# A change to a kernel

A Trainium2 kernel in raw Bass. Each change is traced through the code before it is run; then its result is given, and at the end why.

## The inputs

From the reference program:

~~~python
D_MODEL = 1024
BATCH = 1
SEQ = 256
DEPTH = 2
HEAD_DIM = 64
ROPE_THETA = 10000.0
EPS = 1e-6
Q_BLOCK = 128
A_HEADS = 4
MOBA_BLOCK = 256
MOBA_TOPK = 3
B_HEADS = 8
B_KV_HEADS = 2
WINDOW = 128
C_HEADS = 4
C_HALF = HEAD_DIM // 2
N_BRANCH = 3
D_FF = 2816
CONV_W = 3
A_W = A_HEADS * HEAD_DIM
B_QW = B_HEADS * HEAD_DIM
B_KVW = B_KV_HEADS * HEAD_DIM
C_W = C_HEADS * HEAD_DIM
IN_SIZES = (A_W, A_W, A_W, B_QW, B_KVW, B_KVW, C_W, C_W, C_W, N_BRANCH * D_MODEL)
IN_COLS = sum(IN_SIZES)
SPLIT_POINTS = tuple(np.cumsum(IN_SIZES)[:-1].tolist())
DEPTH_2 = 4
N_MIXERS = 3
RET_HEADS = 4
RET_DK = D_MODEL // RET_HEADS
RET_DV = 2 * RET_DK
RET_CHUNK = 128
GN_EPS = 1e-5
LRU_WIDTH = (5 * D_MODEL) // 4
LRU_BLOCKS = 10
LRU_BLOCK_DIM = LRU_WIDTH // LRU_BLOCKS
CONV_WIDTH = 4
LRU_C = 8.0
MLA_HEADS = 8
MLA_NOPE = 128
MLA_ROPE = 64
MLA_V = 128
MLA_Q_RANK = 384
MLA_KV_RANK = 256
ATTN_BLOCK = 128
D_FF_2 = 4 * D_MODEL
ROPE_BASE = 10000.0
LN_EPS = 1e-5
RMS_EPS = 1e-6
def setup_inputs(seed=0):
    out = dict(first_inputs(seed))
    for name, value in second_inputs(seed + 1).items():
        if name != "x":
            out[name + "_2"] = value
    return out
def setup_inputs(seed=0):
    import zlib
    import numpy as np
    out = dict(_drawn_inputs(seed))
    spreads = {}
    factors = {'qn_a': 8.0,
     'kn_a': 8.0,
     'qn_b': 8.0,
     'kn_b': 8.0,
     'sinks': 7.847,
     'qn_c': 4.759,
     'kn_c': 4.295,
     'subln': 4.365,
     'mlp_norm': 3.463,
     'conv_b': 5.791,
     'ret_gn_g_2': 8.0,
     'lru_conv_b_2': 8.0,
     'lru_b_a_2': 8.0,
     'lru_b_x_2': 8.0,
     'mla_q_norm_2': 8.0,
     'mla_kv_norm_2': 8.0,
     'mla_w_uq_2': 3.663}
    for name, (base, spread) in spreads.items():
        noise = np.random.default_rng([zlib.crc32(name.encode()), seed]).standard_normal(out[name].shape)
        drawn = base * np.exp(spread * noise) if base else spread * noise
        out[name] = __import__('jax').numpy.asarray(drawn.astype(out[name].dtype))
    for name, factor in factors.items():
        out[name] = (out[name] * factor).astype(out[name].dtype)
    return out
~~~

## The kernel

This version passes the check below. Parts that the changes do not touch are left out, as marked.

~~~python
from contextlib import ExitStack
import numpy as np
import concourse.bass as bass
from concourse import mybir
ALU = mybir.AluOpType
ACT = mybir.ActivationFunctionType
F32 = mybir.dt.float32
F32R = mybir.dt.float32r
I32 = mybir.dt.int32
AX = mybir.AxisListType.X
P = 128
S = 256
TT = S // P
D = 1024
DT = D // P
DEPTH = 2
ROWS_DMAS = 5 * DEPTH
HD = 64
EPS = 1e-6
# ... lines 20 to 28 left out
FFT = FF // P
# ... lines 30 to 32 left out
MH, NOPE, ROPE, MV, QR, KVR = 8, 128, 64, 128, 384, 256
FF2 = 4096
NSLOT, SLOT = 5, 2048
AHEAD = 3
NBANK = 4
MAP = P + S
C_ID = 0
C_CAUSAL = C_ID + P
# ... lines 41 to 48 left out
PF_ATTN, PF_MLP, PF_CB, PF_CW = 0, 8, 16, 60
PF = 192
G_RET, G_LCW, G_LCB, G_BA, G_BX, G_LAM, G_QN, G_KN = 0, 32, 72, 82, 92, 102, 112, 115
G_ALL = 117
NORMS = 8
TAIL, HALVES = 3, 2
T_QA, T_KA, T_QB, T_KB, T_QC, T_KC, T_SUB = 0, 64, 128, 192, 256, 288, 320
# ... lines 56 to 60 left out
    causal = np.where(k <= q, 0.0, -1e30)
# ... lines 62 to 94 left out
        self.r, self.uses, self.fills, self.seq = r, uses, fills, seq
# ... lines 96 to 98 left out
        self.n, self.uses, self.fills = n, [0] * n, [0] * n
# ... lines 100 to 109 left out
def plan():
    slots, banks, tabs, his = Ring(NSLOT), Ring(NBANK), Ring(1), Ring(1)
    def rows(name, tt):
        for h in range(HALVES):
            banks.take(name, (tt, h))
            his.take(name, (tt, h))
    def bank(name, ns, hi=False):
        for n in ns:
            banks.take(name, n)
            if hi:
                his.take(name, n)
    def slot(name, ns, cols=SLOT, dmas=1):
        for n in ns:
            slots.take(name, n, weight=16 * dmas).cols = cols
# ... lines 124 to 249 left out
    for c in range(6, 10):
        slot("lw", [c])
        bank("lw", [c])
    for g in range(2):
        his.take("lru", g)
    slot("lwo", range(5))
    layer_norm(2)
# ... lines 257 to 288 stand in the diff
    layer_norm(5)
    retention(1)
    layer_norm(6)
    mlp(3)
    layer_norm(7)
    return slots, banks, tabs, his
def build(nc, I, out):
    slots, banks, tabs, his = plan()
    with ExitStack() as ctx:
# ... lines 298 to 302 left out
        wlo = [sb(f"slot_lo_{r}", SLOT, dt=F32R) for r in range(NSLOT)]
        whi = [sb(f"slot_hi_{r}", SLOT, dt=F32R) for r in range(NSLOT)]
        raw = [nc.alloc_sbuf_tensor_at(f"slot{r}", [P, SLOT], F32, offset=base + r * SLOT * 4) for r in range(NSLOT)]
# ... lines 306 to 311 left out
        parg = sb("parg", G_ALL)
# ... lines 313 to 317 left out
        arena = sb("arena", 17408)
        zeros = sb("zeros", 512, dt=mybir.dt.bfloat16)
        bank = [ctx.enter_context(nc.psum_tensor(f"bank{r}", [P, 512], F32)) for r in range(NBANK)]
        acc = ctx.enter_context(nc.psum_tensor("acc", [P, TT, D], F32))
        def area(at, *shape):
            n = int(np.prod(shape))
            a = arena[:, at:at + n]
            if len(shape) == 2:
                return a.rearrange("p (a b) -> p a b", b=shape[1])
            if len(shape) == 3:
                return a.rearrange("p (a b c) -> p a b c", b=shape[1], c=shape[2])
            return a
        ident = con[:, C_ID:C_ID + P]
        causal = con[:, C_CAUSAL:C_CAUSAL + MAP]
        band = con[:, C_BAND:C_BAND + MAP]
        cosr, sinr, cos4, sin4 = (trig[:, i, :] for i in range(4))
# ... lines 334 to 358 left out
        rg = area(10240, 16, S)
        rsd = area(14336, RH, MAP)
        lu, lr, li, la, lth, lgt = (area(i * 2560, LT, S) for i in range(6))
        lwa = area(15360, LT, P)
        lwx = tab[:, 0:LW].rearrange("p (n e) -> p n e", e=P)
        mc = area(0, TT, 640)
        mcn = area(1280, TT, 640)
# ... lines 366 to 372 stand in the diff
        mkn = area(11008, 8, S)
        mv = area(13056, TT, D)
        mtm = area(3072, 4, 512)
        y2 = xn
        def parts(i, at, j, jat, *shape):
            n = int(np.prod(shape))
            return [spl[k][:, c:c + n].rearrange("p (a b) -> p a b", b=shape[-1]) if len(shape) == 2 else
                    spl[k][:, c:c + n].rearrange("p (a b c) -> p a b c", b=shape[1], c=shape[2])
                    for k, c in ((i, at), (j, jat))]
        hT = parts(0, 0, 0, 2048, DT, S)
        yT1 = parts(1, 0, 1, 2048, DT, S)
        mrgs = parts(0, 0, 0, 2048, DT, S)
# ... lines 385 to 391 stand in the diff
        slot_full = [sem(f"slot_full{r}") for r in range(NSLOT)]
        slot_hi = [sem(f"slot_hi{r}") for r in range(NSLOT)]
        slot_lo = [sem(f"slot_lo{r}") for r in range(NSLOT)]
        slot_free = [sem(f"slot_free{r}") for r in range(NSLOT)]
        bank_full = [sem(f"bank_full{r}") for r in range(NBANK)]
        bank_read = [sem(f"bank_read{r}") for r in range(NBANK)]
# ... lines 398 to 403 left out
        V = {n: sem(n) for n in names}
        block = ctx.enter_context(nc.Block())
        def full(eng, u):
            eng.wait_ge(bank_full[u.r], u.uses + 1)
# ... lines 408 to 414 left out
            def ahead(self, u):
                self.upto(u.seq + AHEAD)
        def evacuated(eng, u):
            eng.wait_ge(bank_read[u.r], u.uses + 2)
        @block.sync
        def _(sp):
            def load(u, *moves):
                sp.wait_ge(slot_free[u.r], u.uses + 1)
                for dst, src in moves:
                    sp.dma_start(dst, src).then_inc(slot_full[u.r], 16)
            def columns(w, c, n=256, k=8):
# ... lines 426 to 431 stand in the diff
                    return (raw[r][:, :].rearrange("p (k n) -> p k n", n=D),
                            w[c:c + 2 * P, :].rearrange("(k p) n -> p k n", p=P))
                return at
            def put(u, what):
                load(u, what(u.r))
            def gain(half, name, L):
                sp.dma_start(tab[:, half * D:(half + 1) * D], I[name][L:L + 1].to_broadcast([P, D]))\
# ... lines 439 to 441 left out
            for L in range(DEPTH):
                def of(name):
                    return I[name][L]
                for i, c in enumerate((*CHUNKS, *range(9, 21))):
# ... lines 446 to 453 left out
                    if i == 5:
                        for at, n, name in ((T_QA, 64, "qn_a"), (T_KA, 64, "kn_a"), (T_QB, 64, "qn_b"), (T_KB, 64, "kn_b"),
# ... lines 456 to 458 left out
                            sp.dma_start(tokc[:, at:at + n], I[name][L:L + 1]
                                          .to_broadcast([P, n])).then_inc(V["tok_loaded"], 16)
# ... lines 461 to 502 left out
            def retention(n):
# ... lines 504 to 507 left out
                sp.wait_ge(V["tab_free"], u.uses + 1)
                sp.dma_start(tab[:, 0:RH * MAP], I["decay"]).then_inc(V["tab_full"], 16)
# ... lines 510 to 517 left out
            for c in range(5):
                put(slots["lw", c], columns(I["lru_w_in_2"][0], LW + c * 256))
                if c == 2:
                    sp.wait_ge(V["tab_free"], tabs["lg", 0].uses + 1)
# ... lines 522 to 526 left out
            for c in range(5):
                if c == 1:
                    layer_norm(2)
                put(slots["lwo", c], rows(I["lru_w_o_2"][0], c * 256))
            mlp(1)
            def part(u, per, at, w, c, n):
                k = w.shape[0] // P
# ... lines 534 to 542 stand in the diff
                c0, c1 = (2 * i) * (NOPE + ROPE), (2 * i + 1) * (NOPE + ROPE)
                load(u, part(u, 384, 0, w, c0, NOPE), part(u, 384, NOPE, w, c1, NOPE),
                     part(u, 384, 2 * NOPE, w, c0 + NOPE, ROPE), part(u, 384, 2 * NOPE + ROPE, w, c1 + NOPE, ROPE))
            for g in range(2):
                put(slots["mukv", g], columns(I["mla_w_ukv_2"][0], g * D, D, 2))
            for c in range(4):
                put(slots["mwo", c], rows(I["mla_w_o_2"][0], c * 256))
# ... lines 550 to 559 left out
        def _(pe):
            done = []
            def mm(o, w, m, start=True, stop=True, inc=None, transpose=False):
                if transpose:
                    i = nc.tensor.transpose(o, w, ident)
                else:
                    i = nc.tensor.matmul(o, w, m, start=start, stop=stop)
                if inc is not None:
                    i.then_inc(inc, 1)
                elif done:
                    i.then_inc(done.pop(0), 1)
            def product(o, ws, ms, start, stop, inc=None):
                for i, (a, b) in enumerate(((0, 0), (0, 1), (1, 0))):
                    mm(o, ws(a), ms(b), start and i == 0, stop and i == 2, inc if i == 2 else None)
            def freed(u):
                done.append(slot_free[u.r])
            def flush():
                while done:
                    pe.drain().then_inc(done.pop(0), 1)
            def wait(sem, value):
                flush()
                pe.wait_ge(sem, value)
            def arrived(u):
                pe.wait_ge(slot_lo[u.r], u.uses + 1)
# ... lines 584 to 587 left out
            def open_bank(u):
                pe.wait_ge(bank_read[u.r], u.uses + 1)
                return bank[u.r], bank_full[u.r]
            def token_rows(u, o, tt, end=None, fresh=()):
                w, n = wide(u.r), 256
                for k in range(DT):
                    if fresh and k % 4 == 0:
                        evacuated(pe, fresh[k // 4])
                    product(o[:, tt * n:(tt + 1) * n], lambda i: hT[i][:, k, tt * P:(tt + 1) * P],
                            lambda i: w[i][:, k, 0:n], k == 0, k == DT - 1, end if k == DT - 1 else None)
            def token_major(u, b):
                arrived(u)
                o, end = open_bank(b)
                for tt in range(TT):
                    token_rows(u, o, tt, end if tt == TT - 1 else None)
                freed(u)
            def rows_turned(name, src, tt, ready, count):
                flush()
                for h in range(HALVES):
                    pe.wait_ge(ready, count + HALVES * tt + h + 1)
                    o, end = open_bank(banks[name, (tt, h)])
                    for j in range(4):
# ... lines 610 to 616 stand in the diff
                        turned(1)
                    for i, (u, b) in enumerate(pairs):
                        if tt == 0:
                            arrived(u)
                            opened[i] = open_bank(b)
# ... lines 622 to 628 stand in the diff
                o, end = open_bank(b)
                for j in range(2):
                    for tt in range(TT):
                        mm(o[:, j * S + tt * P:j * S + (tt + 1) * P], back[:, i, tt, j * P:(j + 1) * P], None,
                           inc=end if (j, tt) == (1, 1) else None, transpose=True)
# ... lines 634 to 643 left out
            def transposes(b, src, f, nf=2):
                o, end = open_bank(b)
                for j in range(nf):
                    for tt in range(TT):
                        mm(o[:, j * S + tt * P:j * S + (tt + 1) * P], src[:, tt, (f + j) * P:(f + j + 1) * P], None,
                           inc=end if (j, tt) == (nf - 1, TT - 1) else None, transpose=True)
# ... lines 650 to 661 left out
            def tail(us, lhs, ready, turned):
                for tt in range(TT):
                    for i, u in enumerate(us):
                        last = i == TAIL - 1
# ... lines 666 to 672 left out
            def project(name, n, lhs, ready, turned):
                def of(c):
                    return lambda i: lhs[i][:, 2 * c:2 * c + 2, :]
                for c in range(n - TAIL):
                    ready(c)
                    accumulate(slots[name, c], of(c), c == 0)
                flush()
                tail([slots[name, c] for c in range(n - TAIL, n)], [of(c) for c in range(n - TAIL, n)],
                     lambda i: ready(n - TAIL + i), turned)
# ... lines 682 to 694 left out
            def in_sbuf(name, keys=range(4)):
                flush()
                for u in {banks[name, k].r: banks[name, k] for k in keys}.values():
                    evacuated(pe, u)
# ... lines 699 to 702 left out
            def softmax_scores(name, ms, pairs):
                for m in ms:
                    o, end = open_bank(banks[name, m])
                    ab = pairs(m)
                    for tt in range(TT):
                        c0, n = tt * P, (tt + 1) * P
                        for i, (q, k) in enumerate(ab):
                            mm(o[:, c0:c0 + n], q[:, tt * P:(tt + 1) * P], k[:, 0:n], i == 0, i == len(ab) - 1,
                               end if tt == 1 and i == len(ab) - 1 else None)
# ... lines 712 to 722 left out
            def ln_turned(n):
                return lambda tt: rows_turned(f"ln{n}", x, tt, V["ln_scaled"], 4 * n)
# ... lines 725 to 848 left out
            def retention(n):
# ... lines 850 to 860 left out
                wait(V["rot_out"], (8, 19)[n])
# ... lines 862 to 879 left out
                project(k + "wo", 8, ryT, lambda c: pe.wait_ge(V["ry_ready"], 8 * n + c + 1), ln_turned(6 if n else 0))
# ... lines 881 to 889 left out
            for f in range(LT):
                in_sbuf("lw", [f // 2])
                o, end = open_bank(banks["lg", f])
                mm(o[:, 0:S], lwa[:, f, :], lu[:, f, :])
                mm(o[:, S:2 * S], lwx[:, f, :], lu[:, f, :], inc=end)
            done.append(V["tab_free"])
            for c in range(6, 10):
# ... lines 897 to 970 stand in the diff
            flush()
        def col(a, n=1):
            return stat[:, a:a + n]
        def spread(a, *shape):
            n = len(shape)
            if n == 2:
                return a.rearrange("p (a o) -> p a o", o=1).to_broadcast([P, *shape])
# ... lines 978 to 983 left out
        BN, MV, LVAR, LSTD, LR = 444, 480, 488, 490, 492
        C_SSQ, C_VAR, C_STD, C_R = 496, 500, 504, 508
        PROD, JUNK, LSUM, LNEG, LSSQ = 512, 576, 820, 822, 824
        LEPS = 826
        SM = 580
        def sm(g, k, tt=None, j=None):
            a = SM + (g * 6 + k) * 8
            if tt is None:
                return col(a, 8)
            return col(a + tt * 4 + j) if j is not None else col(a + tt * 4, 4)
# ... lines 994 to 1007 left out
        def turned_heads(tts, c, nh, n, cc, ss, tm):
            v, o0, o1 = head_rows(qk, c, nh, n), head_rows(tm[0], 0, nh, n), head_rows(tm[1], 0, nh, n)
            def table(a, b, e):
                return con[:, a:a + TT * n].rearrange("p (t o n) -> p t o n", o=1, n=n)[:, :, :, b:e]\
                    .to_broadcast([P, TT, nh, e - b])
# ... lines 1013 to 1021 left out
        def _(act):
            A = nc.scalar.activation
            def copy(o, i, u, func=ACT.Copy, **kw):
                return A(o, i, func, **kw).then_inc(bank_read[u.r], 1)
# ... lines 1026 to 1078 left out
            def hi_part(name, k, o):
                u = banks[name, k]
                full(act, u)
                k = k if isinstance(k, int) else k[1]
                A(o[0][:, 2 * k:2 * k + 2, :], bank[u.r][:, :].rearrange("p (a s) -> p a s", s=S), ACT.Copy)\
                    .then_inc(V["hi_out"], 1)
# ... lines 1085 to 1115 left out
                def turned(js, g):
                    for i, j in enumerate(js):
                        u = banks[f"pt{L}", j]
                        full(act, u)
                        copy(pt1[:, g % 2, i, :], bank[u.r][:, 0:MAP], u)
# ... lines 1121 to 1182 left out
            def copies(name, k, dst, func=ACT.Copy):
                u = banks[name, k]
                full(act, u)
                copy(dst, bank[u.r][:, :].rearrange("p (a s) -> p a s", s=dst.shape[-1]), u, func=func)
# ... lines 1187 to 1212 left out
            def project(name, n):
                for c in range(n - 1):
                    weights.ahead(slots[name, c])
# ... lines 1216 to 1251 left out
            for c in range(5):
# ... lines 1253 to 1255 left out
                for j in range(2):
                    f = 2 * c + j
                    i = A(lu[:, f, :], bank[u.r][:, j * S:(j + 1) * S], ACT.Identity,
                          scale=parg[:, G_LCW + 30 + f:G_LCW + 31 + f], bias=parg[:, G_LCB + f:G_LCB + f + 1])
# ... lines 1260 to 1268 left out
            for g in range(2):
                fs = slice(5 * g, 5 * g + 5)
# ... lines 1271 to 1273 left out
                act.drain()
                A(lr[:, fs, :], la[:, fs, :], ACT.Square).then_inc(V["lru_exp"], 1)
                weights.ahead(slots["lw", 7 + g])
            for g in range(2):
                fs = slice(5 * g, 5 * g + 5)
                act.wait_ge(V["lru_ratio"], g + 1)
                A(lth[:, fs, :], lth[:, fs, :], ACT.Sqrt).then_inc(V["lru_root"], 1)
# ... lines 1281 to 1283 left out
            for g in range(2):
                fs = slice(5 * g, 5 * g + 5)
                act.wait_ge(V["lru_product"], g + 1)
                A(lyT[0][:, fs, :], lr[:, fs, :], ACT.Copy).then_inc(V["hi_out"], 1)
            project("lwo", 5)
            layer_norm(2)
            weights.ahead(slots["lwo", 4])
# ... lines 1291 to 1331 stand in the diff
            layer_norm(5)
            weights.ahead(slots["w2_2", 16])
            retention(1)
            layer_norm(6)
# ... lines 1336 to 1339 left out
        def _(dve):
            T, TS, TTO = nc.vector.tensor_copy, nc.vector.tensor_scalar, nc.vector.tensor_tensor
            STT, RED = nc.vector.scalar_tensor_tensor, nc.vector.tensor_reduce
            def d():
                dve.drain()
            def split(u):
                dve.wait_ge(slot_hi[u.r], u.uses + 1)
# ... lines 1347 to 1349 left out
            def lo_part(name, k, o):
                u = banks[name, k]
                dve.wait_ge(V["hi_out"], his[name, k].uses + 1)
                k = k if isinstance(k, int) else k[1]
                TTO(o[1][:, 2 * k:2 * k + 2, :], bank[u.r][:, :].rearrange("p (a s) -> p a s", s=S),
                    f32(o[0][:, 2 * k:2 * k + 2, :]), ALU.subtract).then_inc(bank_read[u.r], 1)
            nc.vector.memset(col(LEPS), LN_EPS)
            nc.vector.memset(zeros[:, :], 0.0).then_inc(V["zeroed"], 1)
            def params_out():
                u = banks["par", 0]
                full(dve, u)
                for i in range(DEPTH):
# ... lines 1362 to 1364 left out
                    last = T(par[:, i, 188:192], o[:, 60:64])
                last.then_inc(bank_read[u.r], 1)
            def lo_rows(name, tt):
                for h in range(HALVES):
                    u = banks[name, (tt, h)]
                    dve.wait_ge(V["hi_out"], his[name, (tt, h)].uses + 1)
                    o = [part[:, 4 * h:4 * h + 4, tt * P:(tt + 1) * P] for part in hT]
                    TTO(o[1], bank[u.r][:, :].rearrange("p (a s) -> p a s", s=P), f32(o[0]), ALU.subtract)\
                        .then_inc(bank_read[u.r], 1)
# ... lines 1374 to 1661 left out
            def copies(name, k, dst):
                u = banks[name, k]
                full(dve, u)
                T(dst, bank[u.r][:, :].rearrange("p (a s) -> p a s", s=dst.shape[-1])).then_inc(bank_read[u.r], 1)
# ... lines 1666 to 1698 left out
            def project(name, n):
                for c in range(n - 1):
                    weights.ahead(slots[name, c])
            def softplus():
                TS(col(SPZ, LT), parg[:, G_LAM:G_LAM + LT], -1.0, None, ALU.mult)
                d()
                TTO(col(SPA, LT), parg[:, G_LAM:G_LAM + LT], col(SPZ, LT), ALU.max).then_inc(V["softplus_in"], 1)
# ... lines 1706 to 1728 left out
            def rotated(u, c, s, first, n):
                full(dve, u)
                if n - first >= 2:
                    dve.wait_ge(V["rot_out"], n - 1)
                tm = rtm
                i = bank[u.r][:, :].rearrange("p (a s) -> p a s", s=S)
                for k, table in enumerate((c, s)):
# ... lines 1736 to 1755 stand in the diff
                    weights.ahead(slots[k + "w", c])
                if n == 0:
                    u = banks["par", 1]
                    full(dve, u)
                    T(parg[:, :], bank[u.r][:, 0:G_ALL]).then_inc(bank_read[u.r], 1)
# ... lines 1761 to 1770 left out
                for h in range(RH):
                    b = banks[k + "s", h]
                    full(dve, b)
                    TTO(rsd[:, h, :], bank[b.r][:, 0:MAP], tab[:, h * MAP:(h + 1) * MAP], ALU.mult)\
                        .then_inc(bank_read[b.r], 1)
                dve.drain().then_inc(V["tab_free"], 1)
                for h in range(RH):
                    weights.ahead(slots[k + "w", 16 + 2 * h])
                    us = [banks[k + "o", 2 * h + tt] for tt in range(TT)]
# ... lines 1780 to 1791 left out
                    for tt, u in enumerate(us):
                        TS(ro[:, tt, h * RDV:(h + 1) * RDV], bank[u.r][:, :], col(MV + 2 * tt), col(LR + tt),
                           ALU.subtract, ALU.mult).then_inc(bank_read[u.r], 1)
# ... lines 1795 to 1828 left out
            for c in range(5):
# ... lines 1830 to 1832 left out
                for sh in (1, 2, 3):
                    for j in range(2):
                        f = 2 * c + j
                        tap = G_LCW + 10 * (3 - sh) + f
                        last = STT(out=lu[:, f, sh:S], in0=bank[u.r][:, j * S:(j + 1) * S - sh],
# ... lines 1838 to 1840 left out
                last.then_inc(bank_read[u.r], 1)
            weights.ahead(slots["lw", 5])
            for g in range(2):
                fs = slice(5 * g, 5 * g + 5)
# ... lines 1845 to 1847 left out
                TTO(lr[:, fs, :], lr[:, fs, :], spread(col(SP + 5 * g, 5), 5, S), ALU.mult).then_inc(V["lru_nl"], 1)
            weights.ahead(slots["lw", 6])
            for g in range(2):
                fs = slice(5 * g, 5 * g + 5)
# ... lines 1852 to 1855 left out
            for g in range(2):
                fs = slice(5 * g, 5 * g + 5)
# ... lines 1858 to 1867 left out
            for g in range(2):
                fs = slice(5 * g, 5 * g + 5)
                TTO(lr[:, fs, :], lr[:, fs, :], lgt[:, fs, :], ALU.mult).then_inc(V["lru_product"], 1)
            for g in range(2):
                fs = slice(5 * g, 5 * g + 5)
                dve.wait_ge(V["hi_out"], his["lru", g].uses + 1)
                TTO(lyT[1][:, fs, :], lr[:, fs, :], f32(lyT[0][:, fs, :]), ALU.subtract).then_inc(V["lru_y"], 1)
                if g == 0:
                    weights.ahead(slots["lw", 9])
            project("lwo", 5)
            layer_norm(2)
            weights.ahead(slots["lwo", 4])
# ... lines 1880 to 1948 stand in the diff
            layer_norm(5)
            weights.ahead(slots["w2_2", 16])
            retention(1)
            layer_norm(6)
# ... lines 1953 to 1956 left out
        def _(pool):
            TTO, T, TS = nc.gpsimd.tensor_tensor, nc.gpsimd.tensor_copy, nc.gpsimd.tensor_scalar
            for L in range(DEPTH):
# ... lines 1960 to 1962 left out
                pool.drain()
                gained_heads(TTO, QC1, 32, ((T_QC, 8), (T_KC, 8)))
                pool.drain()
                turned_heads(TTO, QC1, 16, 32, C_CC32, C_SS32, tmc)
                pool.drain()
# ... lines 1968 to 1979 left out
            def rotate(u, n, tm, out1, out2):
# ... lines 1981 to 1983 left out
                TTO(out2, c[:, S:2 * S], s[:, 0:S], ALU.add).then_inc(V["rot_out"], 1)
# ... lines 1985 to 2011 left out
~~~

## The check

Each version is built for the chip and then run in the instruction-level simulator with its race detector on. The run must end, and the outputs must be finite and agree with the reference within bounds. A version can fail by a data race, a semaphore race, a deadlock, NaN or inf, wrong values, a read of memory that it has not written, or a refusal by the build. The simulator fills memory that was never written with NaN and refuses most reads of bytes that still belong to an earlier tile. The race detector takes semaphore waits and drains, with what follows from them, as order. Queue order serves between TensorE's matmuls and transposes, except in the row-tile case below; on another engine it does not order a compute instruction's write after an earlier compute instruction's read, whatever the distance. It also counts as data races, when nothing orders them, two engines on one PSUM bank and 32-partition quadrant, reads included; two matmuls from different row tiles of one tiling mode into one bank and quadrant; and two Pool instructions in which different Q7 cores both read or both write the same 16 partitions, the cores being counted from each operand's start partition. A wait on an engine's compute instruction covers its earlier compute instructions. Most reads of SBUF or PSUM bytes last written under another tensor's name are refused, padding included.

## Change 1, to the kernel above

~~~diff
--- before.py
+++ after.py
@@ -257,32 +257,32 @@
     mlp(1)
     layer_norm(3)
     rows("ln3", 0)
+    slot("mw", [0, 1])
+    bank("mw", [0])
+    rows("ln3", 1)
+    bank("mw", [1])
     slot("mw", [2], dmas=2)
-    slot("mw", [0])
-    bank("mw", [2, 0])
-    rows("ln3", 1)
+    bank("mw", [2])
+    bank("mc", [0, 1])
     bank("mk", [0])
-    slot("mw", [1])
-    bank("mw", [1])
-    bank("mc", range(3))
-    for f in range(3):
+    for f in range(5):
         his.take("mc", f)
     for i in range(4):
         slot("muq", [i], 3 * 2 * (NOPE + ROPE), dmas=4)
-        bank("mq", [i])
-        if i % 2 == 0:
-            bank("mq", [4 + i // 2])
-    slot("mukv", [0])
-    bank("mkv", [0, 1, 4, 6])
-    slot("mukv", [1])
-    bank("mkv", [2, 3, 5, 7])
-    bank("ms", range(4))
-    bank("ms", range(4, 8))
+        bank("mq", ([0, 4], [1], [2, 5], [3])[i])
+        if i == 0:
+            bank("mc", [2])
+    slot("mukv", range(2))
+    bank("mkv", range(4))
+    bank("ms", range(8))
+    bank("mkv", [4, 6])
     bank("mp", range(4))
     bank("my", range(2))
+    bank("mkv", [5, 7])
     bank("mp", range(4, 8))
+    bank("mt", range(2), True)
     bank("my", range(2, 4))
-    bank("mt", range(4), True)
+    bank("mt", range(2, 4), True)
     slot("mwo", range(4))
     layer_norm(4)
     mlp(2)
@@ -366,7 +366,6 @@
         sc2 = area(0, 2, 4, MAP)
         pt2 = area(3072, 2, 4, MAP)
         mcsq = area(15104, TT, 640)
-        mcg = area(6144, 5, S)
         mkp = area(7424, S)
         mqr = area(7936, 4, S)
         mqn = area(8960, 8, S)
@@ -385,7 +384,7 @@
         hid = parts(1, 0, 1, 1536, 3, 2, S)
         ryT = parts(0, 0, 1, 0, 16, S)
         lyT = parts(0, 0, 1, 0, LT, S)
-        mcT = parts(0, 0, 0, 2048, 5, S)
+        mcT = parts(1, 0, 1, 2048, 5, S)
         yT2 = parts(1, 0, 1, 2048, DT, S)
         def f32(a):
             return a.bitcast(F32)
@@ -426,6 +425,11 @@
                 def at(r):
                     return (raw[r][:, 0:k * n].rearrange("p (k n) -> p k n", n=n),
                             w[:, c:c + n].rearrange("(k p) n -> p k n", p=P))
+                return at
+            def half(w, c, i, n=512, to=0):
+                def at(r):
+                    return (raw[r][:, :].rearrange("p (k n) -> p k n", n=512)[:, :, to:to + n],
+                            w[i * 512:(i + 1) * 512, c:c + n].rearrange("(k p) n -> p k n", p=P))
                 return at
             def rows(w, c):
                 def at(r):
@@ -534,9 +538,9 @@
                 return (raw[u.r][:, 0:k * per].rearrange("p (k n) -> p k n", n=per)[:, :, at:at + n],
                         w[:, c:c + n].rearrange("(k p) n -> p k n", p=P))
             u, w = slots["mw", 2], I["mla_w_in_2"][0]
+            for i in range(2):
+                put(slots["mw", i], half(w, 0, i))
             load(u, part(u, 256, 0, w, QR + 128, 192), part(u, 256, 192, w, QR + KVR, ROPE))
-            for c in range(2):
-                put(slots["mw", c], columns(w, c * 256))
             layer_norm(4)
             for i in range(4):
                 u, w = slots["muq", i], I["mla_w_uq_2"][0]
@@ -610,7 +614,24 @@
                         f = 4 * h + j
                         mm(o[:, j * P:(j + 1) * P], src[:, tt, f * P:(f + 1) * P], None, inc=end if j == 3 else None,
                            transpose=True)
-            def head(name, turned, pairs, held=()):
+            def half_rows(u, o, tt, i, end=None):
+                w = [part[u.r][:, :].rearrange("p (k n) -> p k n", n=512) for part in (whi, wlo)]
+                for k in range(4):
+                    product(o[:, :], lambda a: hT[a][:, 4 * i + k, tt * P:(tt + 1) * P], lambda a: w[a][:, k, :],
+                            (i, k) == (0, 0), (i, k) == (1, 3), end if (i, k) == (1, 3) else None)
+            def wide_head(name, turned, us, bs):
+                for tt in range(TT):
+                    if tt:
+                        turned(1)
+                    o, end = open_bank(bs[tt])
+                    for i, u in enumerate(us):
+                        if tt == 0:
+                            arrived(u)
+                        evacuated(pe, banks[name, (tt, i)])
+                        half_rows(u, o, tt, i, end)
+                        if tt:
+                            freed(u)
+            def head(name, turned, pairs):
                 opened = {}
                 for tt in range(TT):
                     if tt:
@@ -622,7 +643,7 @@
                         o, end = opened[i]
                         token_rows(u, o, tt, end if tt else None,
                                    [banks[name, (tt, h)] for h in range(HALVES)] if i == 0 else ())
-                        if tt and u not in held:
+                        if tt:
                             freed(u)
             def turned_back(i, src, b):
                 evacuated(pe, src)
@@ -897,74 +918,115 @@
                 two_tiles(slots["lw", c], banks["lw", c])
             project("lwo", 5, lyT, lambda c: pe.wait_ge(V["lru_y"], 1 if c < 2 else 2), ln_turned(2))
             mlp(1, ln_turned(3))
+            wide_head("ln3", ln_turned(3), [slots["mw", i] for i in range(2)], [banks["mw", tt] for tt in range(TT)])
             u = slots["mw", 2]
-            head("ln3", ln_turned(3), [(slots["mw", c], banks["mw", c]) for c in (2, 0)], held=(u,))
+            arrived(u)
+            o, end = open_bank(banks["mw", 2])
+            for tt in range(TT):
+                token_rows(u, o, tt, end if tt else None)
+            def latents(fs, b):
+                o, end = open_bank(banks["mc", b])
+                for i, f in enumerate(fs):
+                    for tt in range(TT):
+                        mm(o[:, i * S + tt * P:i * S + (tt + 1) * P], mcn[:, tt, f * P:(f + 1) * P], None,
+                           inc=end if (f, tt) == (fs[-1], 1) else None, transpose=True)
+            wait(V["cn_ready"], 1)
+            latents((0, 1), 0)
+            latents((2,), 1)
             o, end = open_bank(banks["mk", 0])
             w = wide(u.r)
             for k in range(DT):
                 product(o[:, 0:S], lambda i: w[i][:, k, P:2 * P],
                         lambda i: hT[i][:, k, :], k == 0, k == DT - 1, end if k == DT - 1 else None)
             freed(u)
-            token_major(slots["mw", 1], banks["mw", 1])
-            wait(V["cn_ready"], 1)
-            for i in range(3):
-                transposes(banks["mc", i], mcn, 2 * i, 2 if i < 2 else 1)
             wait(V["mcT_ready"], 3)
             for i in range(4):
                 u = slots["muq", i]
                 arrived(u)
                 w = [part[u.r][:, 0:3 * 384].rearrange("p (k n) -> p k n", n=384) for part in (whi, wlo)]
-                o, end = open_bank(banks["mq", i])
-                for j in range(2):
+                def straight():
+                    o, end = open_bank(banks["mq", i])
+                    for j in range(2):
+                        for k in range(3):
+                            product(o[:, j * S:(j + 1) * S], lambda a: w[a][:, k, j * P:(j + 1) * P],
+                                    lambda a: mcT[a][:, k, :], k == 0, k == 2, end if (j, k) == (1, 2) else None)
+                def turning(o, end):
                     for k in range(3):
-                        product(o[:, j * S:(j + 1) * S], lambda a: w[a][:, k, j * P:(j + 1) * P],
-                                lambda a: mcT[a][:, k, :], k == 0, k == 2, end if (j, k) == (1, 2) else None)
+                        product(o[:, (i % 2) * S:(i % 2 + 1) * S],
+                                lambda a: w[a][:, k, 2 * NOPE:3 * NOPE],
+                                lambda a: mcT[a][:, k, :], k == 0, k == 2, end if (i % 2, k) == (1, 2) else None)
                 if i % 2 == 0:
-                    turned, turned_end = open_bank(banks["mq", 4 + i // 2])
-                for k in range(3):
-                    product(turned[:, (i % 2) * S:(i % 2 + 1) * S],
-                            lambda a: w[a][:, k, 2 * NOPE:3 * NOPE],
-                            lambda a: mcT[a][:, k, :], k == 0, k == 2, turned_end if (i % 2, k) == (1, 2) else None)
+                    straight()
+                    both = open_bank(banks["mq", 4 + i // 2])
+                    turning(*both)
+                else:
+                    turning(*both)
+                    straight()
                 freed(u)
+                if i == 0:
+                    wait(V["cn_ready"], 2)
+                    latents((3, 4), 2)
+            wait(V["mcT_ready"], 5)
+            def kv(g):
+                u = slots["mukv", g]
+                return u, [part[u.r][:, :].rearrange("p (k h n) -> p k h n", h=4, n=256) for part in (whi, wlo)]
             for g in range(2):
-                u = slots["mukv", g]
+                u, w = kv(g)
                 arrived(u)
-                w = [part[u.r][:, :].rearrange("p (k h n) -> p k h n", h=4, n=256) for part in (whi, wlo)]
                 for i in range(2):
                     o, end = open_bank(banks["mkv", 2 * g + i])
                     for j in range(2):
                         for k in range(2):
                             product(o[:, j * S:(j + 1) * S], lambda a: w[a][:, k, 2 * i + j, 0:P],
                                     lambda a: mcT[a][:, 3 + k, :], k == 0, k == 1, end if (j, k) == (1, 1) else None)
+            def mla_pairs(h):
+                p = 64 * (h % 2)
+                return [(mqn[:, h, :], mkn[:, h, :]), (mqr[p:p + 64, h // 2, :], mkp[p:p + 64, :])]
+            def mla_values(g):
+                u, w = kv(g)
                 for tt in range(TT):
                     o, end = open_bank(banks["mkv", 4 + 2 * tt + g])
                     for k in range(2):
                         product(o[:, :], lambda a: mcT[a][:, 3 + k, tt * P:(tt + 1) * P],
                                 lambda a: w[a][:, k, :, P:2 * P], k == 0, k == 1, end if k == 1 else None)
                 freed(u)
-            def mla_pairs(h):
-                p = 64 * (h % 2)
-                return [(mqn[:, h, :], mkn[:, h, :]), (mqr[p:p + 64, h // 2, :], mkp[p:p + 64, :])]
-            wait(V["rot_out"], 11)
-            in_sbuf("mq", range(4))
-            in_sbuf("mkv", range(8))
-            softmax_scores("ms", range(8), mla_pairs)
-            for g in range(2):
+            def mla_transposes(g):
                 wait(V["mla_probs"], g + 1)
                 for j in range(4):
                     prob_transposes("mp", banks["mp", 4 * g + j], sc2[:, g, j, :])
-                in_sbuf("mp", range(4 * g, 4 * g + 4))
-                for tt in range(TT):
-                    o, end = open_bank(banks["my", 2 * g + tt])
-                    for j in range(4):
-                        h = 4 * g + j
+            def mla_weighted(g):
+                opened = [open_bank(banks["my", 2 * g + tt]) for tt in range(TT)]
+                in_sbuf("mkv", [4 + g, 6 + g])
+                for j in range(4):
+                    h = 4 * g + j
+                    in_sbuf("mp", [h])
+                    for tt in range(TT):
+                        o, end = opened[tt]
                         weighted(o[:, j * P:(j + 1) * P], pt2[:, g, j, :],
                                  lambda k, h=h: mv[:, k, h * P:(h + 1) * P], tt, end if j == 3 else None)
-            in_sbuf("my")
-            for i in range(4):
-                transposes(banks["mt", i], y2, 2 * i)
-            in_sbuf("mt")
-            project("mwo", 4, yT2, lambda c: None, ln_turned(4))
+            def mla_turned(g):
+                in_sbuf("my", [2 * g, 2 * g + 1])
+                for i in (2 * g, 2 * g + 1):
+                    transposes(banks["mt", i], y2, 2 * i)
+            def mla_ready(c):
+                if c == 1:
+                    mla_turned(1)
+                in_sbuf("mt", [c])
+            wait(V["rot_out"], 10)
+            in_sbuf("mq", range(4))
+            in_sbuf("mkv", range(2))
+            softmax_scores("ms", range(4), mla_pairs)
+            wait(V["rot_out"], 11)
+            in_sbuf("mkv", range(2, 4))
+            softmax_scores("ms", range(4, 8), mla_pairs)
+            mla_values(0)
+            mla_transposes(0)
+            mla_weighted(0)
+            mla_values(1)
+            mla_transposes(1)
+            mla_turned(0)
+            mla_weighted(1)
+            project("mwo", 4, yT2, mla_ready, ln_turned(4))
             mlp(2, ln_turned(5))
             retention(1)
             mlp(3, lambda tt: None)
@@ -1291,41 +1353,70 @@
             mlp(1)
             layer_norm(3)
             weights.ahead(slots["w2_1", 16])
-            weights.ahead(slots["mw", 2])
+            weights.ahead(slots["mw", 0])
+            for tt in range(TT):
+                u = banks["mw", tt]
+                full(act, u)
+                copy(mc[:, tt, 0:512], bank[u.r][:, :], u)
+                evacuated(act, u)
+                last = A(mcsq[:, tt, 0:QR], mc[:, tt, 0:QR], ACT.Square, accum_out=col(C_SSQ + tt))
+            last.then_inc(V["ckv_squared"], 1)
+            act.wait_ge(V["ckv_var"], 1)
+            A(col(C_STD, 2), col(C_VAR, 2), ACT.Sqrt).then_inc(V["ckv_std"], 1)
+            weights.ahead(slots["mw", 1])
+            def latents(fs):
+                for f in fs:
+                    u = banks["mc", (0, 0, 1, 2, 2)[f]]
+                    full(act, u)
+                    j = (0, 1, 0, 0, 1)[f]
+                    A(mcT[0][:, f, :], bank[u.r][:, j * S:(j + 1) * S], ACT.Copy, scale=parg[:, G_QN + f:G_QN + f + 1])\
+                        .then_inc(V["hi_out"], 1)
+            latents(range(3))
             u = banks["mw", 2]
             full(act, u)
             copy(mc[:, :, 512:640], bank[u.r][:, :].rearrange("p (t n) -> p t n", t=TT)[:, :, 0:P], u)
-            for c in range(2):
-                weights.ahead(slots["mw", c])
-                copies("mw", c, mc[:, :, c * 256:(c + 1) * 256])
-            for c in range(3):
-                evacuated(act, banks["mw", c])
-            for i, (c0, n) in enumerate(((0, QR), (QR, KVR))):
-                for tt in range(TT):
-                    last = A(mcsq[:, tt, c0:c0 + n], mc[:, tt, c0:c0 + n], ACT.Square, accum_out=col(C_SSQ + 2 * i + tt))
+            evacuated(act, u)
+            for tt in range(TT):
+                last = A(mcsq[:, tt, QR:QR + KVR], mc[:, tt, QR:QR + KVR], ACT.Square, accum_out=col(C_SSQ + 2 + tt))
             last.then_inc(V["ckv_squared"], 1)
-            act.wait_ge(V["ckv_var"], 1)
-            A(col(C_STD, 4), col(C_VAR, 4), ACT.Sqrt).then_inc(V["ckv_std"], 1)
-            for f in range(3):
-                n = 2 if f < 2 else 1
-                evacuated(act, banks["mc", f])
-                A(mcT[0][:, 2 * f:2 * f + n, :], mcg[:, 2 * f:2 * f + n, :], ACT.Copy).then_inc(V["hi_out"], 1)
+            act.wait_ge(V["ckv_var"], 2)
+            A(col(C_STD + 2, 2), col(C_VAR + 2, 2), ACT.Sqrt).then_inc(V["ckv_std"], 1)
+            u = banks["mk", 0]
+            full(act, u)
+            copy(mkp[:, :], bank[u.r][:, 0:S], u)
+            weights.ahead(slots["mw", 2])
             for i in range(4):
-                weights.ahead(slots["muq", i])
+                if i % 2:
+                    copies("mq", 4 + i // 2, mqr[:, i - 1:i + 1, :])
                 copies("mq", i, mqn[:, 2 * i:2 * i + 2, :])
-            for g in range(2):
-                weights.ahead(slots["mukv", g])
-                for i in (2 * g, 2 * g + 1):
-                    copies("mkv", i, mkn[:, 2 * i:2 * i + 2, :])
-            for g in range(2):
+                if i == 0:
+                    latents((3, 4))
+                if i < 3:
+                    weights.ahead(slots["muq", i])
+            for i in range(4):
+                copies("mkv", i, mkn[:, 2 * i:2 * i + 2, :])
+            weights.ahead(slots["muq", 3])
+            def mla_exps(g):
                 exps("mla_max", "mla_probs", g, g + 1, (NOPE + ROPE) ** -0.5, sc2)
+            def values_out(g):
+                copies("mkv", 4 + g, mv[:, 0:1, g * 512:(g + 1) * 512])
+            mla_exps(0)
+            weights.ahead(slots["mukv", 0])
+            values_out(0)
+            mla_exps(1)
+            values_out(1)
             for j in range(4):
                 u = banks["mp", 4 + j]
                 full(act, u)
                 copy(pt2[:, 1, j, :], bank[u.r][:, 0:MAP], u)
-            for i in range(4):
+            for i in range(2):
                 hi_part("mt", i, yT2)
-            project("mwo", 4)
+            weights.ahead(slots["mukv", 1])
+            weights.ahead(slots["mwo", 0])
+            for i in range(2, 4):
+                hi_part("mt", i, yT2)
+            for c in range(1, 3):
+                weights.ahead(slots["mwo", c])
             layer_norm(4)
             weights.ahead(slots["mwo", 3])
             mlp(2)
@@ -1736,20 +1827,18 @@
                     last = TTO(tm[:, 2 * (n % 2) + k, :].rearrange("p (a s) -> p a s", s=S), i,
                                table.rearrange("p (o s) -> p o s", o=1).to_broadcast([P, 2, S]), ALU.mult)
                 last.then_inc(bank_read[u.r], 1)
-            def exchanged(u, i, out, n):
-                full(dve, u)
-                w = out.shape[-1] * (out.shape[1] if len(out.shape) == 3 else 1)
+            def exchanged(a, i):
+                w = a.shape[1] * S
                 def of(a, rows=slice(0, P)):
                     return a[rows, 0:w].rearrange("p (a s) -> p a s", s=S)
-                def table(a, rows=slice(0, P)):
-                    return a[rows, :].rearrange("p (o s) -> p o s", o=1).to_broadcast([a[rows, :].shape[0], w // S, S])
+                def table(t, rows=slice(0, P)):
+                    return t[rows, :].rearrange("p (o s) -> p o s", o=1).to_broadcast([t[rows, :].shape[0], w // S, S])
                 for b in range(4):
                     r, to = slice(32 * b, 32 * b + 32), slice(32 * (b ^ 1), 32 * (b ^ 1) + 32)
-                    TTO(of(mtm[:, 2 * i + 1, :], to), of(bank[u.r], r), table(sin4, r), ALU.mult)
-                TTO(of(mtm[:, 2 * i, :]), of(bank[u.r]), table(cos4), ALU.mult).then_inc(bank_read[u.r], 1)
-                d()
-                TTO(out if len(out.shape) == 3 else out.rearrange("p (a s) -> p a s", s=S), of(mtm[:, 2 * i, :]),
-                    of(mtm[:, 2 * i + 1, :]), ALU.add).then_inc(V["rot_out"], 1)
+                    TTO(of(mtm[:, 2 * i + 1, :], to), a[r, :, :], table(sin4, r), ALU.mult)
+                TTO(of(mtm[:, 2 * i, :]), a, table(cos4), ALU.mult)
+                d()
+                TTO(a, of(mtm[:, 2 * i, :]), of(mtm[:, 2 * i + 1, :]), ALU.add).then_inc(V["rot_out"], 1)
             def retention(n):
                 k, n0 = f"r{n}", (0, 11)[n]
                 for c in (8, 9):
@@ -1880,69 +1969,79 @@
             mlp(1)
             layer_norm(3)
             weights.ahead(slots["w2_1", 16])
-            weights.ahead(slots["mw", 2])
             weights.ahead(slots["mw", 0])
-            exchanged(banks["mk", 0], 0, mkp, 8)
-            weights.ahead(slots["mw", 1])
-            dve.wait_ge(V["ckv_squared"], 1)
-            TS(col(C_VAR, 2), col(C_SSQ, 2), 1.0 / QR, EPS, ALU.mult, ALU.add)
-            TS(col(C_VAR + 2, 2), col(C_SSQ + 2, 2), 1.0 / KVR, EPS, ALU.mult, ALU.add).then_inc(V["ckv_var"], 1)
-            dve.wait_ge(V["ckv_std"], 1)
-            nc.vector.reciprocal(col(C_R, 4), col(C_STD, 4))
-            d()
-            for i, (c0, n) in enumerate(((0, QR), (QR, KVR))):
+            def normed(i, c0, n):
+                dve.wait_ge(V["ckv_squared"], i + 1)
+                TS(col(C_VAR + 2 * i, 2), col(C_SSQ + 2 * i, 2), 1.0 / n, EPS, ALU.mult, ALU.add).then_inc(V["ckv_var"], 1)
+                dve.wait_ge(V["ckv_std"], i + 1)
+                nc.vector.reciprocal(col(C_R + 2 * i, 2), col(C_STD + 2 * i, 2))
+                d()
                 for tt in range(TT):
                     last = TS(mcn[:, tt, c0:c0 + n], mc[:, tt, c0:c0 + n], col(C_R + 2 * i + tt), None, ALU.mult)
-            last.then_inc(V["cn_ready"], 1)
-            for i in range(3):
-                u = banks["mc", i]
+                last.then_inc(V["cn_ready"], 1)
+            def latents(fs):
+                for f in fs:
+                    u, j = banks["mc", (0, 0, 1, 2, 2)[f]], (0, 1, 0, 0, 1)[f]
+                    dve.wait_ge(V["hi_out"], his["mc", (1, 1, 2, 4, 4)[f]].uses + 1)
+                    last = STT(out=mcT[1][:, f, :], in0=bank[u.r][:, j * S:(j + 1) * S],
+                               scalar=parg[:, G_QN + f:G_QN + f + 1], in1=f32(mcT[0][:, f, :]), op0=ALU.mult,
+                               op1=ALU.subtract).then_inc(V["mcT_ready"], 1)
+                    if f in (1, 2, 4):
+                        dve.drain().then_inc(bank_read[u.r], 1)
+            normed(0, 0, QR)
+            weights.ahead(slots["mw", 1])
+            latents(range(3))
+            normed(1, QR, KVR)
+            weights.ahead(slots["mw", 2])
+            latents((3, 4))
+            weights.ahead(slots["muq", 0])
+            evacuated(dve, banks["mk", 0])
+            exchanged(mkp.rearrange("p (a s) -> p a s", s=S), 0)
+            weights.ahead(slots["muq", 1])
+            evacuated(dve, banks["mq", 4])
+            exchanged(mqr[:, 0:2, :], 0)
+            weights.ahead(slots["muq", 2])
+            evacuated(dve, banks["mq", 5])
+            exchanged(mqr[:, 2:4, :], 1)
+            def mla_max(g):
+                masked_max("ms", range(4 * g, 4 * g + 4), sc2, g, causal, (NOPE + ROPE) ** -0.5, "mla_max")
+            def values_out(g):
+                u = banks["mkv", 6 + g]
                 full(dve, u)
-                for j in range(2 if i < 2 else 1):
-                    f = 2 * i + j
-                    last = TS(mcg[:, f, :], bank[u.r][:, j * S:(j + 1) * S], parg[:, G_QN + f:G_QN + f + 1], None,
-                              ALU.mult)
-                last.then_inc(bank_read[u.r], 1)
-            for f in range(3):
-                n = 2 if f < 2 else 1
-                dve.wait_ge(V["hi_out"], his["mc", f].uses + 1)
-                TTO(mcT[1][:, 2 * f:2 * f + n, :], mcg[:, 2 * f:2 * f + n, :], f32(mcT[0][:, 2 * f:2 * f + n, :]),
-                    ALU.subtract).then_inc(V["mcT_ready"], 1)
-            for i in range(4):
-                weights.ahead(slots["muq", i])
-                if i % 2:
-                    exchanged(banks["mq", 4 + i // 2], i // 2, mqr[:, i - 1:i + 1, :], 9 + i // 2)
-            def values_out(i):
-                tt, g = i // 2, i % 2
-                u = banks["mkv", 4 + i]
-                full(dve, u)
-                T(mv[:, tt, g * 512:(g + 1) * 512], bank[u.r][:, :]).then_inc(bank_read[u.r], 1)
-            weights.ahead(slots["mukv", 0])
-            values_out(0)
-            values_out(2)
-            weights.ahead(slots["mukv", 1])
-            values_out(1)
-            values_out(3)
-            for g in range(2):
-                masked_max("ms", range(4 * g, 4 * g + 4), sc2, g, causal, (NOPE + ROPE) ** -0.5, "mla_max")
-            for g in range(2):
-                dve.wait_ge(V["mla_probs"], g + 1)
-                nc.vector.reciprocal(sm(g, 4), sm(g, 2))
-                d()
-                if g == 0:
-                    for j in range(4):
-                        u = banks["mp", j]
-                        full(dve, u)
-                        T(pt2[:, 0, j, :], bank[u.r][:, 0:MAP]).then_inc(bank_read[u.r], 1)
-                    d()
+                T(mv[:, 1, g * 512:(g + 1) * 512], bank[u.r][:, :]).then_inc(bank_read[u.r], 1)
+            def mla_out(g):
                 for tt in range(TT):
                     u = banks["my", 2 * g + tt]
                     full(dve, u)
                     TTO(y2[:, tt, g * 512:(g + 1) * 512].rearrange("p (h n) -> p h n", n=P),
                         bank[u.r][:, :].rearrange("p (h n) -> p h n", n=P), spread(sm(g, 4, tt), 4, P), ALU.mult)\
                         .then_inc(bank_read[u.r], 1)
-            for i in range(4):
+            def mla_divisors(g):
+                dve.wait_ge(V["mla_probs"], g + 1)
+                nc.vector.reciprocal(sm(g, 4), sm(g, 2))
+                d()
+            mla_max(0)
+            weights.ahead(slots["muq", 3])
+            mla_max(1)
+            values_out(0)
+            mla_divisors(0)
+            for j in range(4):
+                u = banks["mp", j]
+                full(dve, u)
+                T(pt2[:, 0, j, :], bank[u.r][:, 0:MAP]).then_inc(bank_read[u.r], 1)
+            mla_out(0)
+            weights.ahead(slots["mukv", 0])
+            values_out(1)
+            mla_divisors(1)
+            for i in range(2):
                 lo_part("mt", i, yT2)
-            project("mwo", 4)
+            mla_out(1)
+            weights.ahead(slots["mukv", 1])
+            weights.ahead(slots["mwo", 0])
+            for i in range(2, 4):
+                lo_part("mt", i, yT2)
+            for c in range(1, 3):
+                weights.ahead(slots["mwo", c])
             layer_norm(4)
             weights.ahead(slots["mwo", 3])
             mlp(2)
~~~

### Trace

1. Hunks in order.
- `plan`: reorders `mw`, `mc`, `mk`, `mq`, `mkv`, `mp`, `my`, `mt`; takes five `mc` entries of `his`.
- Areas: `mcg` goes; `mcT` moves from `spl[0]` to `spl[1]`.
- SP: new `half`; `mw` 0 and 1 become 512-row by 512-column blocks, loaded before `mw` 2.
- PE helpers: new `half_rows`, `wide_head`; `head` loses `held`.
- PE body: latents in two groups, scores split, values later.
- ACT: norms split in two (`ckv_squared`, `ckv_var`, `ckv_std`); direct latents; copies of `mk`, `mq` 4 and 5, and half of the values.
- DVE: `exchanged` works in place on SBUF through `mtm`; `normed`, `latents`, later stages reordered.

2. Do the weight blocks match? `half(w, 0, i)` puts rows `i*512..i*512+511`, columns 0..511, in a view of 4 x 512 = 2048 columns. `half_rows` multiplies `hT[a][:, 4 * i + k, ...]` by `w[a][:, k, :]`, and `evacuated(pe, banks[name, (tt, i)])` covers features 4i..4i+3. The first product has (i,k)=(0,0), the last (1,3) with `end`. The output is 512 fp32, one bank. `mw` 2 holds columns 512..703 and again 640..703, so `mc` gets 512..639 and the `mk` product gets the doubled rope columns. This closes.

3. Do plan and PE agree on banks? With ln3 (0,0) called bank 0: mw0=2, ln3 (1,0)=3, (1,1)=0, mw1=1, mw2=2, mc0=3, mc1=0, mk0=1, mq0=2, mq4=3, mc2=0, mq1=1, mq2=2, mq5=3, mq3=0, mkv0..3=1,2,3,0, ms0..7 from 1, mkv4=1, mkv6=2, mp0..3=3,0,1,2, my0=3, my1=0, mkv5=1, mkv7=2, mp4..7=3,0,1,2, mt0=3, mt1=0, my2=1, my3=2, mt2=3, mt3=0. PE opens them in this order: `turning(*both)` precedes `straight()` at odd `i`, and `mla_ready(1)` opens mt2 and mt3 last.

4. Can it lock? mq0 needs mw2 read; ACT does that after `latents(range(3))`, which needs only mc0 and mc1. mc2 needs mc1 released: DVE's drain at f=2 does it. `wait(V["cn_ready"], 2)` needs `normed(1, ...)`, fed by ACT's second squares. mq3 (bank 0) needs mc2 released, which DVE does after ACT's `latents((3, 4))` in trip i=0. mkv4 (bank 1) needs ms4 read by `mla_max(1)`. mp4 (bank 3) needs my0 read by `mla_out(0)`. mt2 needs mt0's `lo_part`, which comes before the later project step. No cycle appears.

5. Slots: with mw0 as 0, the sequence runs mw2=2, muq0..3=3..6, mukv0=7, mukv1=8, mwo0..3=9..12. `ahead(X)` reaches X+3, whose slot last held X-2. ACT's `ahead(muq1)` reaches mukv0 and needs mw2 freed, after the `mk` product. `ahead(mwo 2)` needs mwo0 freed, which needs mt0. These proceed.

6. Does ACT share a bank with DVE in the latents? For f=0 and f=1 DVE waits on `his["mc", 1].uses + 1`, so ACT has finished both reads of mc0. f=2 waits on entry 2; f=3 and f=4 wait on entry 4. `dve.drain().then_inc(bank_read[u.r], 1)` at f in (1, 2, 4) gives one release per bank. The Trainium skill's PSUM page says even two readers on one bank and quadrant collide; these waits keep them apart. The STT has one PSUM input and a `[P,1]` scalar at `G_QN + f`, 112..116, within 117 columns.

7. Does `mcT` meet other data? It takes 5 x 256 columns at 0 and 2048 of `spl[1]`. `hid` lies there, but the mc banks are filled after the mlp's matmuls on PE. `yT2` overlaps it: ACT writes it after mt0 is full, and mt0 follows `mla_values(1)`, the last reader, on PE. `bank_full` closes this.

8. Norm columns: `col(C_SSQ + tt)` then `col(C_SSQ + 2 + tt)`, with `C_VAR` and `C_STD` in matching pairs. `evacuated(act, u)` stands between the copy and the square; `d()` stands between reciprocal and TS. Ordered.

9. `exchanged` by hand. First call: `exchanged(mkp..., 0)`, w=256. Four TTOs write `mtm[to, 1, 0:256]`, one writes `mtm[:, 0, 0:256]`, then `d()`, then `TTO(a, of(mtm[:, 2 * i, :]), of(mtm[:, 2 * i + 1, :]), ALU.add).then_inc(V["rot_out"], 1)` reads both and raises `rot_out` to 9. Inputs `a[r]` and `sin4[r]` start in the same quadrant, and `d()` orders the in-place rewrite of `a`.

10. Second call: `exchanged(mqr[:, 0:2, :], 0)`, again i=0, w=512. Its first TTO writes `mtm[32:64, 1, 0:512]`, which includes columns 0..255 that the first call's add reads on the same partitions. What orders that write after that read? Printed between them: `weights.ahead(slots["muq", 1])` and `evacuated(dve, banks["mq", 4])`. The only `d()` of the second call comes after its writes.

11. Could a wait close it indirectly? `evacuated` waits on ACT's copy of mq4, which follows PE's `bank_full` at muq1. PE reached that through slot_lo of muq1, split by `ahead(mw1)` before the first exchange, and through `mcT_ready`, all earlier than the add. No one waits on `rot_out` until PE's `wait(V["rot_out"], 10)`, which needs the second exchange itself. The mukv0 split begins with a wait on `slot_hi`; ACT's split there depends on PE's freeing of mw2 and ACT's earlier work, not on the add. The rest of `split` and `upto` are left out; the printed part shows no drain.

12. The old code reused `mtm` index 0 too, but the removed `d()` after `nc.vector.reciprocal(col(C_R, 4), col(C_STD, 4))` stood between mk's add and mq4's writes. Now `normed`'s drains and the drain at f=4 all precede the mk exchange. `rotated` guards its own temporaries with `dve.wait_ge(V["rot_out"], n - 1)`; `exchanged` has no such wait. Queue order on the vector engine is not order for a write after a read, so the pair is unordered.

13. Third call uses i=1, `mtm` 2 and 3, untouched before. `pt2[:, 0]` later covers `mtm`, but PE's `rot_out` waits of 10 and 11 come before the transposes it depends on. `sc2` over `mc` and `mcn` follows PE's transposes through the ms banks. `mv` ends at 15104, where `mcsq` starts.

14. Weighing: arithmetic, banks and slots hold. The one open place is the reuse of `mtm[:, 0:2]` by the mq4 exchange after the mk exchange's add, with no drain or wait back. It does not depend on a schedule, since the detector goes by order. Only a drain, or a wait that follows from the add, inside the unseen parts of `split` and `upto` would close it. The forecast is a data race on `mtm`.

Verdict before the run: it fails with a data race (chance of passing: 13 in 100).

### Result

The version failed with a data race.

~~~text
RaceCondition: Single-core race (core 0)
WRITE(arena) without proper synchronization with prior op READ(arena) which is DVE instruction #1113, but this WRITE is only synchronized with DVE instructions through #1112.
Prior Instruction I-20645 : DVE TensorTensor out=[dt.float32@arena_set+7424:[[17408, 128], [1, 256]]] in=[dt.float32@arena_set+3072:[[17408, 128], [1, 256]], dt.float32@arena_set+3584:[[17408, 128], [1, 256]]] op=AluOpType.add  update:S[rot_out]++1
Current Instruction I-20649 : DVE TensorTensor wait:S[bank_read1]>=93 out=[dt.float32@arena_set+560640:[[17408, 32], [1, 512]]] in=[dt.float32@arena_set+7936:[[17408, 32], [1, 512]], dt.float32@trig_set+768:[[1024, 32], [0, 2], [1, 256]]] op=AluOpType.mult 
~~~

## Trying a fix

Step 10 found it: I-20645, `mkp`'s add, reads 3072 and 3584, and I-20649, the `mqr[:, 0:2, :]` exchange, rewrites 3584 (partition 32) after `bank_read1`, without a drain. The middle exchange needs the other buffer pair; its own `d()` then protects the third's reuse.

~~~diff
--- before.py
+++ after.py
@@ -2000,8 +2000,8 @@
             weights.ahead(slots["muq", 1])
             evacuated(dve, banks["mq", 4])
-            exchanged(mqr[:, 0:2, :], 0)
+            exchanged(mqr[:, 0:2, :], 1)
             weights.ahead(slots["muq", 2])
             evacuated(dve, banks["mq", 5])
-            exchanged(mqr[:, 2:4, :], 1)
+            exchanged(mqr[:, 2:4, :], 0)
             def mla_max(g):
                 masked_max("ms", range(4 * g, 4 * g + 4), sc2, g, causal, (NOPE + ROPE) ** -0.5, "mla_max")
~~~

The `mq` 4 exchange now writes `mtm` 2 and 3, which the `mkp` add does not read. Its `d()` completes that add before the `mq` 5 exchange rewrites 0 and 1. Counts of `rot_out`, banks and space stay the same. The main remaining risk is a second fault in the reordered attention stages or in a left-out helper, hidden so far by this early stop. Chance of passing: 82 in 100.

The patched version passed the check.

The pass confirms that the change runs with the race gone and that no second fault lay behind it in the simulator; the patched version was not run on a chip. The patch cures the fault: the neighbouring exchanges use separate `mtm` pairs, and the drain that already stands in each call orders the later reuse. It adds no drain or wait and gives up no part of the change. A `d()` at the head of `exchanged` would also serve.

## Why change 1 failed

The deciding rule is the check's: queue order outside TensorE does not order a compute instruction's write after an earlier compute instruction's read. The old kernel reused index 0 too, with the `d()` after `reciprocal(col(C_R, 4), col(C_STD, 4))` between.

On a chip the Trainium skill's Vector page points to no harm: in its model an instruction whose output starts in another quadrant than the last one waits for all earlier Vector instructions. The add starts at partition 0, this write at 32, and unprinted split writes would come after the add. Not run.

The trace in hindsight. The forecast was right, and step 10 decided it. Steps 11 and 14 left open whether the unseen `split` drains, and the result settles that nothing there closes the pair. Step 12 rightly found the lost `d()`.

Step 13 is false in "`pt2[:, 0]` later covers `mtm`": `pt2[:, 0]` is 3072 to 4607, while `mtm` runs to 5119, so its last 512 columns lie in `pt2[:, 1]`. The waits on `rot_out` 10 and 11 serve both halves. The pass of the patched version fits the trace's closing of the other places in the simulator; it settles nothing about the chip.

To carry over. When a change moves calls that share a scratch buffer on an engine other than TensorE, check that a drain, or a wait that follows from the last read of one call, still orders that read before the first write of the next call with the same index. Drains moved ahead of both no longer serve, and neither does a wait that does not follow from that read, such as `evacuated(dve, banks["mq", 4])` here.
